# A change to a kernel

A Trainium2 kernel in raw Bass. Each change is traced through the code before it is run; then its result is given, and at the end why.

## The inputs

From the reference program:

~~~python
D_MODEL = 1024
BATCH = 1
SEQ = 512
DEPTH = 1
HEAD_DIM = 64
RWKV_HEADS = 16
RWKV_DIM = RWKV_HEADS * HEAD_DIM
DECAY_LORA = 64
AAA_LORA = 64
GATE_LORA = 160
GN_EPS = HEAD_DIM * 1e-5
RWKV_IN = 3 * RWKV_DIM + DECAY_LORA + AAA_LORA + GATE_LORA
DIL_GROUPS = ((128, 1), (512, 4), (2048, 16))
HEADS_PER_GROUP = 4
ATTN_HEADS = 3 * HEADS_PER_GROUP
ATTN_DIM = ATTN_HEADS * HEAD_DIM
ATTN_OUT_DIM = HEADS_PER_GROUP * HEAD_DIM
IN_SPLITS = (RWKV_DIM, RWKV_DIM, RWKV_DIM, DECAY_LORA, AAA_LORA, GATE_LORA,
             ATTN_DIM, ATTN_DIM, ATTN_DIM, D_MODEL, D_MODEL)
N_IN = RWKV_IN + 3 * ATTN_DIM + 2 * D_MODEL
MEM_LEN = 256
XATTN_HEADS = 4
XATTN_HEAD_DIM = D_MODEL // XATTN_HEADS
FFN_DIM = 4 * D_MODEL
NORM_EPS = 1e-6
DEPTH_2 = 2
F_WIDTH = D_MODEL
F_GROUP_DIM = 128
F_GROUPS = F_WIDTH // F_GROUP_DIM
RET_HEADS = 4
RET_DK = D_MODEL // RET_HEADS
RET_DV = D_MODEL // RET_HEADS
RET_QK = RET_HEADS * RET_DK
RET_V = RET_HEADS * RET_DV
CHUNK = 128
N_MOD = 6
def setup_inputs(seed=0):
    out = dict(first_inputs(seed))
    for name, value in second_inputs(seed + 1).items():
        if name != "x":
            out[name + "_2"] = value
    return out
def setup_inputs(seed=0):
    import zlib
    import numpy as np
    out = dict(_drawn_inputs(seed))
    spreads = {}
    factors = {'norm_mix_g': 3.945,
     'w2': 3.452,
     'a0': 4.133,
     'k_k': 5.35,
     'k_a': 3.173,
     'gn_w': 8.0,
     'gn_b': 8.0,
     'norm_x_g': 8.0,
     'norm_mem_g': 8.0,
     'norm_ffn_g': 3.089,
     'norm1_g_2': 7.319,
     'norm2_g_2': 6.045,
     'conv_b_2': 6.457,
     'final_g_2': 2.843}
    for name, (base, spread) in spreads.items():
        noise = np.random.default_rng([zlib.crc32(name.encode()), seed]).standard_normal(out[name].shape)
        drawn = base * np.exp(spread * noise) if base else spread * noise
        out[name] = __import__('jax').numpy.asarray(drawn.astype(out[name].dtype))
    for name, factor in factors.items():
        out[name] = (out[name] * factor).astype(out[name].dtype)
    return out
~~~

## The kernel

This version passes the check below. Parts that the changes do not touch are left out, as marked.

~~~python
from contextlib import ExitStack
import numpy as np
import concourse.bass as bass
from concourse import mybir
P = 128
F32 = mybir.dt.float32
F32R = mybir.dt.float32r
ALU = mybir.AluOpType
ACT = mybir.ActivationFunctionType
AX_X = mybir.AxisListType.X
D = 1024
S = 512
M = 256
KT = D // P
TC = S // P
CH = 64
NC = S // CH
# ... lines 18 to 20 left out
FF1 = 4096 // P
FF2 = 2816 // P
# ... lines 23 to 28 stand in the diff
ADA = 48
EPS = 1e-6
# ... lines 31 to 47 left out
def chunks_of(n, size=8):
    return [(a, min(size, n - a)) for a in range(0, n, size)]
class Plan:
    def __init__(self):
        self.tiles, self.stages, self.source, self.conv, self.splits, self.gates = [], {}, [], [], {}, {}
# ... lines 53 to 65 left out
        self.stages[name] = (start, len(self.tiles))
# ... lines 67 to 72 left out
        self.stages[name] = (start, len(self.tiles))
# ... lines 74 to 83 left out
        self.stages[name] = (start, len(self.tiles))
        self.gates[name] = [at[0, j] for j in range(n)], [at[1, j] for j in range(n)]
    def token_major(self, name, weight, layer, col, cols, token_tiles, src="A1"):
# ... lines 87 to 94 left out
        self.stages[name] = (start, len(self.tiles))
# ... lines 96 to 98 left out
    def place(self):
        on, uses, nxt = {}, [0] * BANKS, 0
        for t, T in enumerate(self.tiles):
# ... lines 102 to 106 left out
            T["on"] = dict(on)
# ... lines 108 to 114 stand in the diff
    for half in range(2):
# ... lines 116 to 134 left out
    p.split("x_o", "A2", 8, "mem_v")
# ... lines 136 to 142 stand in the diff
        p.split(f"hidden{c}", "A2", n, before)
# ... lines 144 to 150 stand in the diff
        for h in range(XH):
# ... lines 152 to 155 left out
        p.split(f"ret{l}", "A2", 8, f"fourier_out{l}")
# ... lines 157 to 163 stand in the diff
            p.split(f"ff{l}_{c}", "A2", n, before)
# ... lines 165 to 170 left out
def build_program(nc, plan, ap, out):
    tiles, stages, conv, splits = plan.tiles, plan.stages, plan.conv, plan.splits
    n_units = len(plan.source)
    last_block = {}
    for t, T in enumerate(tiles):
        for i, (u, _, _) in enumerate(T["blocks"]):
# ... lines 177 to 180 left out
        if i == len(tiles[t]["blocks"]) - 1:
            UNIT_FREE[u] = ("tile_done", t + 1)
# ... lines 183 to 186 left out
    with ctx:
# ... lines 188 to 190 left out
        def sem(name):
            if name not in sems:
                sems[name] = ctx.enter_context(nc.semaphore(name))
            return sems[name]
# ... lines 195 to 199 left out
        acts = {"A2": sb("act2", [P, 2, KT, S], F32R), "A1": sb("act1", [P, 2, KT, S], F32R),
                "YA": sb("act_attn", [P, 2, 2, S], F32R)}
        params = sb("params", [P, PTOTAL])
        table = sb("table", [P, TTOTAL])
        tmp = sb("tmp", [P, 2, S])
        squares = sb("squares", [P, 2, S])
        square_sum = sb("square_sum", [P, S])
# ... lines 207 to 210 left out
        banks = [ctx.enter_context(nc.psum_tensor(f"bank{i}", [P, 512], F32)) for i in range(8)]
# ... lines 212 to 224 left out
        def prm(name, j=0, n=1):
            return params[:, PCOL[name][0] + j:PCOL[name][0] + j + n]
        def tab(name):
            return table[:, TCOL[name][0]:TCOL[name][1]]
        ident, ones, heads, strict, incl, ident_c, reset = (
            tab(n) for n in ("ident", "ones", "heads", "strict", "incl", "ident_c", "reset"))
        level = tab("level").rearrange("p (l s) -> p l s", s=CH)
        H = take(KT, S)
        MERGED = take(KT, S)
# ... lines 234 to 265 left out
        PT = take(1280)
# ... lines 267 to 277 left out
        XPT = take(2, S)
# ... lines 279 to 310 left out
        mods = small[:, 0:2 * ADA]
        scaled = small[:, 2 * ADA:2 * ADA + 32]
# ... lines 313 to 315 left out
        both_gains = small[:, 2 * ADA + 72:2 * ADA + 80]
        spare = small[:, 4 * ADA - 1:4 * ADA]
        def shifts_of(l, i):
            return mods[:, ADA * l + 24 * i:ADA * l + 24 * i + KT]
# ... lines 320 to 323 left out
        def bank_of(t):
            return tiles[t]["bank"]
        def evacuated(eng, t):
            eng.wait_ge(sem(f"bank_free{bank_of(t)}"), tiles[t]["use"])
# ... lines 328 to 344 left out
                for i, (u, _, _) in enumerate(tiles[t]["blocks"]):
# ... lines 346 to 348 left out
        def tile_done(eng, t):
            eng.wait_ge(sem("tile_done"), t + 1)
# ... lines 351 to 386 left out
        def side_made(eng, name, p):
            eng.wait_ge(sem("side_made"), sum(1 for n, _ in SIDE[:SIDE_AT[name, p] + 1] if n not in ("kb", "vb")))
        def rsqrt(n):
            return stats[:, n % 2, :]
        def beside(p):
            if p + 2 < PAIRS:
                return list(range(*stages[f"rkv{p + 2}"]))
# ... lines 394 to 418 stand in the diff
            for u in range(n_units):
                k = u % RING
                n = u - first_up - AHEAD - 1
                for i in (ada_units(n) if 0 <= n < ADA_SPAN else ()):
                    if i == 0:
                        sp.wait_ge(sem("x_done"), 1)
                    if i >= 4:
                        sp.wait_ge(sem("ada_used"), i - 3)
                    sp.dma_start(ADA_W[:, i % 4, :], ap["ada"][i]).then_inc(sem(f"ada_landed{i % 4}"), 16)
                if u == 2:
                    sp.wait_ge(sem("ld_x3"), 16)
# ... lines 430 to 438 stand in the diff
            def low_weights(end):
                for u in range(done[0], min(end, n_units)):
                    k = u % RING
                    pool.wait_ge(sem("w_high"), u + 1)
                    if u >= RING:
                        unit_free(pool, u - RING)
                    for c in range(0, UNIT, UNIT // 4):
                        cols = slice(c, c + UNIT // 4)
                        ins = nc.gpsimd.tensor_tensor(w_lo[:, k, cols], w_raw[:, k, cols], w_hi[:, k, cols].bitcast(F32),
                                                      ALU.subtract)
                    ins.then_inc(sem("w_low"), 1)
# ... lines 450 to 457 stand in the diff
                x = rsqrt(r)[:, 0:cols]
                nc.gpsimd.tensor_tensor(x, x, exponent[:, 0:cols], ALU.pow).then_inc(sem("inverse_ready"), 1)
            low_weights(n_units)
# ... lines 461 to 470 stand in the diff
                    if only is not None and i != only:
                        continue
# ... lines 473 to 481 stand in the diff
                        w = T["width"]
# ... lines 483 to 486 left out
                        nc.tensor.matmul(o, xs[0], wl, start=False, stop=False)
# ... lines 488 to 502 stand in the diff
                pe.wait_ge(sem("sq_used"), s)
                if requests[0]:
                    pe.wait_ge(sem("stats_ready"), requests[0])
                for c in range(n // P):
                    cols = slice(c * P, (c + 1) * P)
                    nc.tensor.matmul(banks[5][:, c:c + 1], square_sum[:, cols], ones[:, 0:1], start=(c == 0), stop=False,
                                     skip_group_check=True)
                pe.wait_ge(sem("sq_ready"), s + 1)
                for c in range(n // P):
                    cols = slice(c * P, (c + 1) * P)
# ... lines 513 to 518 stand in the diff
                pe.wait_ge(sem("inverse_ready"), r + 1)
                for c in range(n // P):
                    for i in range(per):
                        w = P // per
                        at = first + per * c + i
                        mm = nc.tensor.matmul(bank[w * i:w * (i + 1), c * P:(c + 1) * P],
                                              rsqrt(r)[:, at:at + 1].to_broadcast([P, w]), ident,
                                              start=True, stop=True)
                mm.then_inc(sem("spread_again" if again else "spread"), 1)
# ... lines 528 to 531 left out
            def opening(name, split, count):
                together(range(stages[name][0], stages[name][0] + count), split)
            def stage(name, split, n=S, norm=None, opened=0):
                opening(name, split, opened)
                for t in range(stages[name][0] + opened, stages[name][1]):
                    tile(t, splits[split][0], n)
                if norm:
                    sum_last(norm)
                    spread(banks[4])
# ... lines 541 to 559 left out
                    pe.wait_ge(sem("low_done"), splits["n_mix"][1])
# ... lines 561 to 586 left out
                    pe.wait_ge(sem("tmp_ready"), splits["y_attn"][0] + 1)
# ... lines 588 to 801 left out
                tile(t, splits["n_mem"][0], M)
# ... lines 803 to 807 left out
                tile(stages["x_q"][0] + j, splits["n_x"][0])
# ... lines 809 to 811 left out
                    tile(x_out + j, splits["x_o"][0], only=k)
            opening("x_q", "n_x", 2)
            for hd in range(XH):
# ... lines 815 to 841 left out
                if hd:
                    pe.wait_ge(sem("tmp_ready"), splits["x_o"][0] + 2 * hd)
# ... lines 844 to 847 left out
                mm.then_inc(sem("x_y"), 1)
# ... lines 849 to 858 stand in the diff
                    k = i % ADA
# ... lines 860 to 862 left out
            for c, _ in enumerate(chunks_of(FF1)):
                for name, split in ((f"up{c}", "n_ffn"), (f"down{c}", f"hidden{c}")):
# ... lines 865 to 871 stand in the diff
                        i = t - stages["up0"][0] - 2
# ... lines 873 to 889 left out
            for l in range(LAYERS):
# ... lines 891 to 902 left out
                def fourier_tokens(j):
# ... lines 904 to 907 left out
                    if j >= 2:
                        pe.wait_ge(sem("tmp_ready"), splits[f"fourier{l}"][0] + j - 1)
# ... lines 910 to 914 left out
                    for c in range(2):
                        o = b[:, 2 * P:4 * P]
# ... lines 917 to 925 stand in the diff
                fourier_group(KT - 2)
# ... lines 927 to 939 left out
                for hd in range(XH):
# ... lines 941 to 957 left out
                        pe.wait_ge(sem("tmp_ready"), splits[f"ret{l}"][0] + 2 * hd)
# ... lines 959 to 978 left out
                    spread(banks[6])
# ... lines 980 to 991 stand in the diff
            counts = {}
            def done(ins, signal, wait=False):
                counts[signal] = counts.get(signal, 0) + 1
                ins.then_inc(sem(signal), 1)
                if wait:
                    act.wait_ge(sem(signal), counts[signal])
            def follow(t):
                T = tiles[t]
                again = T["rows"] and tiles[t + 1]["blocks"][0][0] == T["blocks"][0][0]
                last = min(max(u for u, _, _ in T["blocks"]) + (0 if again else 2), n_units - 1)
                if t == len(tiles) - 1:
                    last = n_units - 1
                cast_to(last)
# ... lines 1005 to 1012 left out
            def take_tile(t, dst, n=S, func=ACT.Copy, scale=1.0, b0=0):
                if t not in NOW[0] and t not in NOW[1] and not tiles[t]["rows"]:
                    follow(t)
                tile_done(act, t)
# ... lines 1017 to 1028 stand in the diff
                us = sorted({u for t in ts for u, _, _ in tiles[t]["blocks"]})
# ... lines 1030 to 1032 left out
            def cast_opening(name, count):
                cast_to(max(u for t in range(stages[name][0], stages[name][0] + count) for u, _, _ in tiles[t]["blocks"]))
            def highs(split, shifts=None):
                for j, q in enumerate(range(*splits[split])):
                    high(q, None if shifts is None else shifts[:, j:j + 1])
            def square(name, j, src, n=S):
                s = squares_before(name) + j
# ... lines 1040 to 1045 stand in the diff
            act.dma_start(params[:], ap["params"]).then_inc(sem("ld_params"), 16)
# ... lines 1047 to 1265 left out
            cast_to(tiles[t0]["blocks"][-1][0])
# ... lines 1267 to 1273 left out
                take_tile(stages["x_q"][0] + j, XQ[:, j, :], scale=1.0 / 16)
            x_query(0)
            x_query(1)
            for hd in range(XH):
# ... lines 1278 to 1288 left out
                for m in range(2):
                    ins = nc.scalar.copy(XPT[:, m, :], banks[m][:])
# ... lines 1291 to 1293 left out
                for d in range(2):
                    high(splits["x_o"][0] + 2 * hd + d)
# ... lines 1296 to 1308 stand in the diff
                for t in range(t0, t1):
# ... lines 1310 to 1312 left out
                    if t - t0 >= 2:
                        act.wait_ge(sem("tmp_ready"), q + t - t0 - 1)
                    nc.scalar.activation(RELU[:, i % 2, :], banks[bank_of(t)][:], ACT.Relu).then_inc(
                        sem(f"bank_free{bank_of(t)}"), 1)
# ... lines 1317 to 1320 left out
                for t in range(t0, t1):
                    follow(t)
                    if c == 3:
# ... lines 1324 to 1328 left out
                        nc.scalar.activation(scaled_squares[:, j % 2, :], H[:, j, :], ACT.Square,
# ... lines 1330 to 1336 stand in the diff
                        if KT * l + j >= 2:
# ... lines 1338 to 1359 left out
                        cast_to(tiles[t0]["blocks"][-1][0] + min(c, 2))
# ... lines 1361 to 1365 left out
                for hd in range(XH):
# ... lines 1367 to 1382 left out
                            act.wait_ge(sem("tmp_ready"), splits[f"ret{l}"][0] + 2 * hd)
# ... lines 1384 to 1399 left out
                    for d in range(2):
                        high(splits[f"ret{l}"][0] + 2 * hd + d)
# ... lines 1402 to 1415 stand in the diff
                    for j in range(n):
                        i = FF2 * l + a + j
                        for half in range(2):
                            if 2 * i + half >= 2:
                                act.wait_ge(sem("conv_done"), 2 * i + half - 1)
# ... lines 1421 to 1423 left out
                        if j:
# ... lines 1425 to 1435 stand in the diff
            V_ = nc.vector
            def do(ins, signal="vector_step", value=None):
                if value is None:
                    value = counts[signal] = counts.get(signal, 0) + 1
                ins.then_inc(sem(signal), 1)
                dve.wait_ge(sem(signal), value)
            def take_tile(t, make_op):
# ... lines 1443 to 1453 stand in the diff
                    do(V_.scalar_tensor_tensor(o, x, shift, h, ALU.add, ALU.subtract), "low_done")
            def split_all(split, make_op, shifts=None):
                q0, q1 = splits[split]
                for q in range(q0, q1):
                    make_op(q - q0, tmp[:, q % 2, :])
                    if q > q0:
                        low(q - 1, None if shifts is None else shifts[:, q - 1 - q0:q - q0])
                low(q1 - 1, None if shifts is None else shifts[:, q1 - 1 - q0:q1 - q0])
            def statistic(src, count, cols, eps):
                r = counts.get("stats_ready", 0)
                if r >= 2:
                    dve.wait_ge(sem("spread"), r - 1)
                if eps is None:
                    do(V_.tensor_scalar(rsqrt(r)[:, 0:cols], src, count, None, ALU.max), "stats_ready")
                else:
                    do(V_.tensor_scalar(rsqrt(r)[:, 0:cols], src, 1.0 / count, eps, ALU.mult, ALU.add), "stats_ready")
            def spread_out():
                dve.wait_ge(sem("spread"), counts["stats_ready"])
            def add_squares(name, j, n=S):
                s = squares_before(name) + j
                if 0 <= j < KT - 1:
# ... lines 1475 to 1480 stand in the diff
                spread_out()
            def scaled_by(dst, src, g, signal, n=S):
                do(V_.scalar_tensor_tensor(dst, src, g, banks[4][:, 0:n], ALU.mult, ALU.mult), signal)
            def add_to_h(t, j, scale=None):
                if scale is None:
                    take_tile(t, lambda b: V_.tensor_tensor(H[:, j, :], H[:, j, :], b[:], ALU.add))
                else:
                    take_tile(t, lambda b: V_.scalar_tensor_tensor(H[:, j, :], b[:], scale, H[:, j, :], ALU.mult,
                                                                   ALU.add))
# ... lines 1490 to 1544 left out
                    do(V_.tensor_copy(tmp[:, q_attn % 2, :], banks[7][:]), "tmp_ready")
# ... lines 1546 to 1550 left out
            do(V_.tensor_copy(tmp[:, (q_attn + 1) % 2, :], banks[7][:]), "tmp_ready")
# ... lines 1552 to 1579 left out
                    dve.wait_ge(sem("spread"), r - 1)
                do(V_.tensor_scalar(rsqrt(r), banks[4][:, 0:8], 1e-24, None, ALU.max), "stats_ready")
# ... lines 1582 to 1746 left out
                    do(V_.tensor_copy(tmp[:, (q + j) % 2, :], YB[:, j, :]), "tmp_ready")
# ... lines 1748 to 1770 left out
                do(V_.tensor_tensor(tmp[:, (q + j) % 2, :], MERGED[:, j, :], GATES[:, j, :], ALU.add), "tmp_ready")
# ... lines 1772 to 1791 left out
            for hd in range(XH):
# ... lines 1793 to 1802 left out
                for d in range(2):
                    q = splits["x_o"][0] + 2 * hd + d
# ... lines 1805 to 1816 stand in the diff
                    block_, k = divmod(u % ADA, KT)
                    dve.wait_ge(sem(f"ada_landed{u % 4}"), 16 * (u // 4 + 1))
                    if u >= ADA and k == 0:
                        dve.wait_ge(sem("ada_summed"), (u - ADA) // KT + 1)
# ... lines 1821 to 1830 left out
                    do(V_.tensor_tensor(d, r, r, ALU.mult), "tmp_ready")
# ... lines 1832 to 1852 left out
            dve.wait_ge(sem("sq_used"), squares_before("final") + KT)
            dve.wait_ge(sem("scaled_sq_used"), KT)
            r = counts["stats_ready"]
            dve.wait_ge(sem("spread"), r - 1)
# ... lines 1857 to 1860 left out
            do(V_.tensor_scalar(two, two, EPS, None, ALU.add), "stats_ready")
            do(V_.tensor_tensor(both_gains, scaled[:, 0:KT], prm("g_final", 0, KT), ALU.mult))
            dve.wait_ge(sem("inverse_ready"), r + 1)
            do(V_.tensor_tensor(two, two, one, ALU.mult), "both_inverses")
# ... lines 1865 to 1883 stand in the diff
                                                   ALU.mult), "final_done")
# ... lines 1885 to 1900 left out
                    do(V_.tensor_copy(d.rearrange("p (k two) -> p k two", two=2)[:, :, 1], b[:, 256:512]), "tmp_ready")
# ... lines 1902 to 1943 left out
                        do(V_.tensor_tensor(tmp[:, q % 2, :], RY[:, d, :], banks[6][:], ALU.mult), "tmp_ready")
                    for d in range(2):
                        low(splits[f"ret{l}"][0] + 2 * hd + d)
                for j0, j1 in ((0, KT - 2), (KT - 2, KT - 1), (KT - 1, KT)):
# ... lines 1948 to 1958 stand in the diff
                    t0 = stages[f"ff_in{l}_{c}"][0]
                    def gated(j, d):
# ... lines 1961 to 1969 left out
# ... lines 1970 to 1982 stand in the diff
# ... lines 1983 to 2044 left out
    for u, src in enumerate(plan.source):
# ... lines 2046 to 2090 left out
~~~

## The check

Each version is built for the chip and then run in the instruction-level simulator with its race detector on. The run must end, and the outputs must be finite and agree with the reference within bounds. A version can fail by a data race, a semaphore race, a deadlock, NaN or inf, wrong values, a read of memory that it has not written, or a refusal by the build. The simulator fills memory that was never written with NaN and refuses most reads of bytes that still belong to an earlier tile. The race detector takes semaphore waits and drains, with what follows from them, as order. Queue order serves between TensorE's matmuls and transposes, except in the row-tile case below; on another engine it does not order a compute instruction's write after an earlier compute instruction's read, whatever the distance. It also counts as data races, when nothing orders them, two engines on one PSUM bank and 32-partition quadrant, reads included; two matmuls from different row tiles of one tiling mode into one bank and quadrant; and two Pool instructions in which different Q7 cores both read or both write the same 16 partitions, the cores being counted from each operand's start partition. A wait on an engine's compute instruction covers its earlier compute instructions. Most reads of SBUF or PSUM bytes last written under another tensor's name are refused, padding included.

## Change 1, to the kernel above

~~~diff
--- before.py
+++ after.py
@@ -23,6 +23,7 @@
 LAYERS = 2
 RING = 4
 AHEAD = 2
+TAIL, W2 = 3, S // 2
 BANKS = 4
 ARENA = 21000
 UNIT = 1024
@@ -108,7 +109,12 @@
     def split(self, name, buf, n, free_after, but=0):
         self.splits[name] = (len(self.conv), len(self.conv) + n)
         for j in range(n):
-            self.conv.append((buf, j, self.stages[free_after][1] - but if free_after else 0))
+            self.conv.append((buf, j, self.stages[free_after][1] - but if free_after else 0, slice(0, S)))
+    def split_halves(self, name, buf, free_after):
+        self.splits[name] = (len(self.conv), len(self.conv) + 2 * KT)
+        for h in range(2):
+            for j in range(KT):
+                self.conv.append((buf, j, self.stages[free_after][1] if h else 0, slice(W2 * h, W2 * (h + 1))))
 def make_plan():
     p = Plan()
     p.split("n_mix", "A1", 8, None)
@@ -136,7 +142,7 @@
     p.plain("x_out", "xa_wo", 0, 0, 8, src="A2")
     for j, t in enumerate(range(p.stages["x_q"][0], p.stages["x_out"][0] + 1)):
         p.tiles[t]["bank"] = 2 + j % 2
-    p.split("n_ffn", "A1", 8, "x_q")
+    p.split_halves("n_ffn", "A1", "x_q")
     before = "x_out"
     for c, (a, n) in enumerate(chunks_of(FF1)):
         p.plain(f"up{c}", "ffn_w1", 0, P * a, n)
@@ -144,7 +150,10 @@
         p.plain(f"down{c}", "ffn_w2", 0, 0, 8, row=P * a, k=n, src="A2")
         before = f"down{c}"
     for l in range(LAYERS):
-        p.split(f"n1_{l}", "A1", 8, "up3" if l == 0 else "ff_in0_2")
+        if l == 0:
+            p.split("n1_0", "A1", 8, "up3")
+        else:
+            p.split_halves(f"n1_{l}", "A1", f"ff_in{l - 1}_2")
         p.plain(f"fourier_in{l}", "w_in_2", l, 0, 8)
         p.split(f"fourier{l}", "A2", 8, before)
         p.gated(f"fourier_out{l}", ("w_in_2", l, 5120, "A1"), ("w_fourier_2", l, 0, "A2"), 8)
@@ -157,7 +166,7 @@
         p.gated(f"ret_out{l}", ("w_in_2", l, 6144, "A1"), ("w_ret_2", l, 0, "A2"), 8)
         p.split(f"m{l}", "A1", 8, f"ret_out{l}", 2)
         p.plain(f"out{l}", "w_out_2", l, 0, 8)
-        p.split(f"n2_{l}", "A1", 8, f"out{l}")
+        p.split_halves(f"n2_{l}", "A1", f"out{l}")
         before = f"ret_out{l}"
         for c, (a, n) in enumerate(chunks_of(FF2)):
             p.pairs(f"ff_in{l}_{c}", ("ffn_up_2", l, P * a, "A1"), ("ffn_up_2", l, P * (FF2 + a), "A1"), n)
@@ -394,25 +403,39 @@
             t = stages["gate_a"][0] + 4 * (p + 2 - PAIRS)
             return list(range(t, t + 4))
         NORMS = ["mix", "mem", "x", "ffn", "final", "n2_0", "n1_1", "n2_1", "out"]
+        CLOSED = {"ffn": "x_out"}
+        for l in range(LAYERS):
+            CLOSED[f"n2_{l}"] = f"out{l}"
+            CLOSED["out" if l == LAYERS - 1 else f"n1_{l + 1}"] = f"ff_out{l}_{len(chunks_of(FF2)) - 1}"
+        FULL = KT - TAIL
         def squares_before(name):
-            return 8 * NORMS.index(name)
+            return sum(FULL + 2 * TAIL if n in CLOSED else KT for n in NORMS[:NORMS.index(name)])
+        def half_square(name, j, h):
+            return squares_before(name) + FULL + TAIL * h + j - FULL
+        def half_tile(name, j):
+            return TAIL * list(CLOSED).index(name) + j - FULL
+        def half_cols(h):
+            return slice(W2 * h, W2 * (h + 1))
+        def half_requests(name):
+            t = stages[CLOSED[name]][1] - 1
+            return [(t, TC // 2, 1), (t, TC // 2, 3)]
         REQUESTS = [(None, TC)]
         REQUESTS += [(stages["rkv0"][1] - 1, 2 * TC)]
         for p in range(PAIRS):
             last = stages[f"rkv{p + 1}"][1] - 1 if p + 1 < PAIRS else stages["gate_a"][0] + 3
             REQUESTS += [(last, 2 * TC)] * ((p > 0) + (p + 1 < PAIRS))
         REQUESTS += [(stages["gate_a"][1] - 1, 2 * TC)]
-        REQUESTS += [(stages["mix_out"][0] + 4, M // P), (stages["mem_k"][1] - 1, TC), (stages["x_out"][1] - 1, TC),
-                     (stages[f"down{len(chunks_of(FF1)) - 1}"][1] - 1, TC)]
+        REQUESTS += [(stages["mix_out"][0] + 4, M // P), (stages["mem_k"][1] - 1, TC)] + half_requests("ffn")
+        REQUESTS += [(stages[f"down{len(chunks_of(FF1)) - 1}"][1] - 1, TC)]
         REQUESTS[-1] = (REQUESTS[-1][0], 2 * TC)
         for l in range(LAYERS):
             if l:
-                REQUESTS += [(stages[f"ff_out{l - 1}_{len(chunks_of(FF2)) - 1}"][1] - 1, TC)]
+                REQUESTS += half_requests(f"n1_{l}")
             for hd in range(XH):
                 before = f"ret_k{l}_{hd + 1}" if hd + 1 < XH else f"ret_g{l}_{hd}"
                 REQUESTS += [(stages[before][1] - 1, TC)]
-            REQUESTS += [(stages[f"out{l}"][1] - 1, TC)]
-        REQUESTS += [(len(tiles) - 1, TC)]
+            REQUESTS += half_requests(f"n2_{l}")
+        REQUESTS += half_requests("out")
         @block.sync
         def _(sp):
             first_up = min(u for u, _, _ in tiles[stages["up0"][0]]["blocks"])
@@ -430,9 +453,11 @@
                 if u >= RING:
                     sp.wait_ge(sem("w_low"), u - RING + 1)
                 sp.dma_start(w_raw[:, k, :], ap["weights"][u]).then_inc(sem(f"w_landed{k}"), 16)
-            sp.wait_ge(sem("y_done"), KT)
-            sp.dma_start(out, H).then_inc(sem("stored"), 16)
-            sp.wait_ge(sem("stored"), 16)
+            pieces = [(0, 0, 4), (0, 4, 8), (1, 0, 2), (1, 2, 4), (1, 4, 6), (1, 6, 8)]
+            for h, j0, j1 in pieces:
+                sp.wait_ge(sem("y_done"), KT * h + j1)
+                sp.dma_start(out[:, j0:j1, half_cols(h)], H[:, j0:j1, half_cols(h)]).then_inc(sem("stored"), 16)
+            sp.wait_ge(sem("stored"), 16 * len(pieces))
         @block.gpsimd
         def _(pool):
             done = [0]
@@ -450,8 +475,9 @@
                 done[0] = max(done[0], min(end, n_units))
             nc.gpsimd.memset(exponent[:], -0.5).then_inc(sem("exponent_set"), 1)
             pool.wait_ge(sem("exponent_set"), 1)
-            for r, (t, cols) in enumerate(REQUESTS):
-                low_weights(max(u for u, _, _ in tiles[t]["blocks"]) + 1 + AHEAD if t is not None else AHEAD)
+            for r, (t, cols, *ahead) in enumerate(REQUESTS):
+                ahead = ahead[0] if ahead else AHEAD
+                low_weights(max(u for u, _, _ in tiles[t]["blocks"]) + 1 + ahead if t is not None else AHEAD)
                 pool.wait_ge(sem("stats_ready"), r + 1)
                 if r >= 2:
                     pool.wait_ge(sem("spread"), r - 1)
@@ -461,10 +487,14 @@
         @block.tensor
         def _(pe):
             seen = {"low": 0, "weights": 0}
-            def tile(t, first_conv, n=S, only=None):
+            def tile(t, first_conv, n=S, only=None, half=None, norm=None):
                 T = tiles[t]
-                if T["previous"] is not None and not only:
+                if T["previous"] is not None and not only and half != 1:
                     evacuated(pe, T["previous"])
+                if norm and half == 1:
+                    pe.wait_ge(sem("half_taken"), half_tile(norm, t - stages[CLOSED[norm]][0]) + 1)
+                cols = slice(0, n) if half is None else half_cols(half)
+                late = KT if conv[first_conv][3] == half_cols(0) and half != 0 else 0
                 src = acts[T["src"]]
                 dst = banks[bank_of(t)]
                 for i, (u, col, k) in enumerate(T["blocks"]):
@@ -473,9 +503,10 @@
                     if u + 1 > seen["weights"]:
                         pe.wait_ge(sem("w_low"), u + 1)
                         seen["weights"] = u + 1
-                    if first_conv + k + 1 > seen["low"]:
-                        pe.wait_ge(sem("low_done"), first_conv + k + 1)
-                        seen["low"] = first_conv + k + 1
+                    made = first_conv + late + k + 1
+                    if made > seen["low"]:
+                        pe.wait_ge(sem("low_done"), made)
+                        seen["low"] = made
                     s = u % RING
                     first, last = i == 0, i == len(T["blocks"]) - 1
                     if T["rows"]:
@@ -488,15 +519,17 @@
                         mm = nc.tensor.matmul(o, xs[1], wh, start=False, stop=last)
                     else:
                         wh, wl = w_hi[:, s, col:col + P], w_lo[:, s, col:col + P]
-                        xh, xl = src[:, 0, k, 0:n], src[:, 1, k, 0:n]
-                        o = dst[:, 0:n]
+                        xh, xl = src[:, 0, k, cols], src[:, 1, k, cols]
+                        o = dst[:, cols]
                         nc.tensor.matmul(o, wh, xh, start=first, stop=False)
                         nc.tensor.matmul(o, wh, xl, start=False, stop=False)
                         mm = nc.tensor.matmul(o, wl, xh, start=False, stop=last)
-                    if last_block[u] == (t, i) and not last:
+                    if last_block[u] == (t, i) and not last and half != 0:
                         mm.then_inc(sem("unit_used"), 1)
-                if last:
+                if last and half != 0:
                     mm.then_inc(sem("tile_done"), 1)
+                elif last and norm:
+                    mm.then_inc(sem("half_done"), 1)
             requests = [0]
             def sum_last(name, n=S):
                 s = squares_before(name) + KT - 1
@@ -513,6 +546,44 @@
                     mm = nc.tensor.matmul(banks[5][:, c:c + 1], squares[:, s % 2, cols], ones[:, 0:1], start=False,
                                           stop=True, skip_group_check=True)
                 mm.then_inc(sem("sq_used"), 1)
+            def sum_half(name, h):
+                s = half_square(name, KT - 1, h)
+                pe.wait_ge(sem("sq_used"), s)
+                pe.wait_ge(sem("stats_ready"), requests[0])
+                chunks = range(TC // 2 * h, TC // 2 * (h + 1))
+                for c in chunks:
+                    nc.tensor.matmul(banks[5][:, c:c + 1], square_sum[:, c * P:(c + 1) * P], ones[:, 0:1],
+                                     start=(c == chunks[0]), stop=False, skip_group_check=True)
+                pe.wait_ge(sem("sq_ready"), s + 1)
+                for c in chunks:
+                    mm = nc.tensor.matmul(banks[5][:, c:c + 1], squares[:, s % 2, c * P:(c + 1) * P], ones[:, 0:1],
+                                          start=False, stop=True, skip_group_check=True)
+                mm.then_inc(sem("sq_used"), 1)
+            def closing(name, split, norm, first=0):
+                t0, t1 = stages[name]
+                for t in range(t0 + first, t1 - TAIL):
+                    tile(t, splits[split][0])
+                for t in range(t1 - TAIL, t1):
+                    tile(t, splits[split][0], half=0, norm=norm)
+                tile(t1 - 3, splits[split][0], half=1, norm=norm)
+                sum_half(norm, 0)
+                tile(t1 - 2, splits[split][0], half=1, norm=norm)
+                spread(banks[4], W2)
+                tile(t1 - 1, splits[split][0], half=1, norm=norm)
+            def opening_halves(name, split, norm):
+                t0 = stages[name][0]
+                for k in range(KT):
+                    for t in (t0, t0 + 1):
+                        tile(t, splits[split][0], only=k, half=0)
+                    if k == 2:
+                        sum_half(norm, 1)
+                    if k == KT - 2:
+                        spread(banks[7], W2)
+                tile(t0 + 2, splits[split][0], half=0)
+                for k in range(KT):
+                    for t in (t0, t0 + 1):
+                        tile(t, splits[split][0], only=k, half=1)
+                tile(t0 + 2, splits[split][0], half=1)
             def spread(bank, n=S, per=1, first=0, again=False):
                 requests[0] += not again
                 r = requests[0] - 1
@@ -849,10 +920,7 @@
             x_out_blocks(2, range(6))
             for j in range(3):
                 x_out_blocks(j, range(6, KT))
-            for t in range(x_out + 3, stages["x_out"][1]):
-                tile(t, splits["x_o"][0])
-            sum_last("ffn")
-            spread(banks[4])
+            closing("x_out", "x_o", "ffn", 3)
             def modulation(b):
                 pe.wait_ge(sem("ada_used"), KT * (b + 1))
                 for i in range(KT * b, KT * (b + 1)):
@@ -865,7 +933,7 @@
                     opened = 0
                     if name == "up0":
                         opened = 3
-                        opening(name, split, opened)
+                        opening_halves(name, split, "ffn")
                     for t in range(*stages[name]):
                         if t >= stages[name][0] + opened:
                             tile(t, splits[split][0])
@@ -917,9 +985,13 @@
                         nc.tensor.matmul(o, pf[:, 2 + c, 0:P], SEQ_ODD[:, c, 0, :], start=(c == 0), stop=False)
                         mm = nc.tensor.matmul(o, pf[:, 2 + c, P:2 * P], SEQ_ODD[:, c, 1, :], start=False, stop=(c == 1))
                     mm.then_inc(sem("f_made"), 1)
-                opening(f"fourier_in{l}", f"n1_{l}", 2)
+                if l == 0:
+                    opening("fourier_in0", "n1_0", 2)
+                else:
+                    opening_halves(f"fourier_in{l}", f"n1_{l}", f"n1_{l}")
                 for j in range(2, KT):
-                    tile(t0 + j, splits[f"n1_{l}"][0])
+                    if l == 0 or j > 2:
+                        tile(t0 + j, splits[f"n1_{l}"][0])
                     fourier_group(j - 2)
                     if j >= 3:
                         fourier_tokens(j - 3)
@@ -980,12 +1052,17 @@
                     if hd + 1 < XH:
                         head_tiles(hd + 1, "v")
                 gated_stage(f"ret_out{l}", f"n1_{l}", f"ret{l}", 2)
-                stage(f"out{l}", f"m{l}", norm=f"n2_{l}")
+                closing(f"out{l}", f"m{l}", f"n2_{l}")
+                opening_halves(f"ff_in{l}_0", f"n2_{l}", f"n2_{l}")
                 for c, _ in enumerate(chunks_of(FF2)):
-                    stage(f"ff_in{l}_{c}", f"n2_{l}", opened=0 if c else 3)
-                    last = c == len(chunks_of(FF2)) - 1
-                    after = "out" if l == LAYERS - 1 else f"n1_{l + 1}"
-                    stage(f"ff_out{l}_{c}", f"ff{l}_{c}", norm=after if last else None)
+                    for t in range(stages[f"ff_in{l}_{c}"][0] + (0 if c else 3), stages[f"ff_in{l}_{c}"][1]):
+                        tile(t, splits[f"n2_{l}"][0])
+                    if c < len(chunks_of(FF2)) - 1:
+                        stage(f"ff_out{l}_{c}", f"ff{l}_{c}")
+                    else:
+                        closing(f"ff_out{l}_{c}", f"ff{l}_{c}", "out" if l == LAYERS - 1 else f"n1_{l + 1}")
+            sum_half("out", 1)
+            spread(banks[7], W2)
         @block.scalar
         def _(act):
             ahead = [0]
@@ -1017,12 +1094,13 @@
                 nc.scalar.activation(dst, banks[bank_of(t)][:, 0:n], func, scale=scale).then_inc(
                     sem(f"bank_free{bank_of(t)}"), 1)
             def high(q, shift=None, src=None):
-                buf, j, free_after = conv[q]
+                buf, j, free_after, cols = conv[q]
                 act.wait_ge(sem("tmp_ready"), q + 1)
                 if free_after:
                     tile_done(act, free_after - 1)
-                n = M if splits["n_mem"][0] <= q < splits["n_mem"][1] else S
-                o, x = acts[buf][:, 0, j, 0:n], tmp[:, q % 2, 0:n] if src is None else src
+                if splits["n_mem"][0] <= q < splits["n_mem"][1]:
+                    cols = slice(0, M)
+                o, x = acts[buf][:, 0, j, cols], tmp[:, q % 2, cols] if src is None else src
                 ins = nc.scalar.copy(o, x) if shift is None else nc.scalar.activation(o, x, ACT.Identity, bias=shift)
                 ins.then_inc(sem("high_done"), 1)
             def take_together(ts, take, ahead):
@@ -1040,6 +1118,38 @@
                 if s >= 2:
                     act.wait_ge(sem("sq_used"), s - 1)
                 nc.scalar.activation(squares[:, s % 2, 0:n], src, ACT.Square).then_inc(sem("sq_ready"), 1)
+            def square_half(name, j, h):
+                s = half_square(name, j, h)
+                if h:
+                    evacuated(act, stages[CLOSED[name]][0] + j)
+                else:
+                    act.wait_ge(sem("half_taken"), half_tile(name, j) + 1)
+                act.wait_ge(sem("sq_used"), s - 1)
+                nc.scalar.activation(squares[:, s % 2, half_cols(h)], H[:, j, half_cols(h)], ACT.Square).then_inc(
+                    sem("sq_ready"), 1)
+            def closing(name, following=None):
+                t0 = stages[CLOSED[name]][0]
+                for j in range(FULL):
+                    follow(t0 + j)
+                    evacuated(act, t0 + j)
+                    square(name, j, H[:, j, :])
+                follow(t0 + FULL)
+                for j in range(FULL, KT):
+                    square_half(name, j, 0)
+                    if following:
+                        cast_opening(following, 1)
+                for j in range(FULL, KT - 1):
+                    square_half(name, j, 1)
+                    if following:
+                        cast_opening(following, j - FULL + 2)
+            def high_halves(split, norm, following, shifts=None):
+                for i, q in enumerate(range(*splits[split])):
+                    if i == 2:
+                        square_half(norm, KT - 1, 1)
+                    if i == KT - 2:
+                        cast_opening(following, 4)
+                    high(q, None if shifts is None else shifts[:, i % KT:i % KT + 1])
+                cast_opening(following, 5)
             for i in range(4):
                 act.dma_start(H[:, 2 * i:2 * i + 2, :], ap["x"][:, 2 * i:2 * i + 2, :]).then_inc(sem(f"ld_x{i}"), 16)
             act.dma_start(table[:, 0:256], ap["table"][:, 0:256]).then_inc(sem("ld_table"), 16)
@@ -1296,13 +1406,8 @@
             t0 = stages["x_out"][0]
             act.wait_ge(sem("ld_params"), 16)
             done(nc.scalar.activation(c_act, prm("c", 0, 8), ACT.Silu), "c_ready")
-            for t in range(*stages["x_out"]):
-                follow(t)
-                evacuated(act, t)
-                square("ffn", t - t0, H[:, t - t0, :])
-            cast_opening("up0", 4)
-            highs("n_ffn")
-            cast_opening("up0", 5)
+            closing("ffn", "up0")
+            high_halves("n_ffn", "ffn", "up0")
             for c, _ in enumerate(chunks_of(FF1)):
                 q = splits[f"hidden{c}"][0]
                 t0, t1 = stages[f"up{c}"]
@@ -1330,7 +1435,10 @@
                                              scale=prm("g_final", j)).then_inc(sem("scaled_sq_ready"), 1)
             for l in range(LAYERS):
                 act.dma_start(DFT, ap["dft"]).then_inc(sem("fourier_tables"), 16)
-                highs(f"n1_{l}", shifts_of(l, 0))
+                if l == 0:
+                    highs("n1_0", shifts_of(0, 0))
+                else:
+                    high_halves(f"n1_{l}", f"n1_{l}", f"fourier_in{l}", shifts_of(l, 0))
                 t0 = stages[f"fourier_in{l}"][0]
                 for j in range(KT + 2):
                     if j < KT:
@@ -1402,14 +1510,8 @@
                 gates(plan.gates[f"ret_out{l}"][0])
                 for j in range(KT):
                     high(splits[f"m{l}"][0] + j, src=MERGED[:, j, :])
-                t0 = stages[f"out{l}"][0]
-                for t in range(*stages[f"out{l}"]):
-                    follow(t)
-                    evacuated(act, t)
-                    square(f"n2_{l}", t - t0, H[:, t - t0, :])
-                cast_opening(f"ff_in{l}_0", 4)
-                highs(f"n2_{l}", shifts_of(l, 1))
-                cast_opening(f"ff_in{l}_0", 5)
+                closing(f"n2_{l}", f"ff_in{l}_0")
+                high_halves(f"n2_{l}", f"n2_{l}", f"ff_in{l}_0", shifts_of(l, 1))
                 for c, (a, n) in enumerate(chunks_of(FF2)):
                     t0 = stages[f"ff_in{l}_{c}"][0]
                     q = splits[f"ff{l}_{c}"][0]
@@ -1425,11 +1527,14 @@
                             high(q + j - 1)
                     high(q + n - 1)
                     t0 = stages[f"ff_out{l}_{c}"][0]
-                    for t in range(t0, t0 + 8):
-                        follow(t)
-                        if c == len(chunks_of(FF2)) - 1:
-                            evacuated(act, t)
-                            square("out" if l == LAYERS - 1 else f"n1_{l + 1}", t - t0, H[:, t - t0, :])
+                    if c < len(chunks_of(FF2)) - 1:
+                        for t in range(t0, t0 + 8):
+                            follow(t)
+                    elif l < LAYERS - 1:
+                        closing(f"n1_{l + 1}", f"fourier_in{l + 1}")
+                    else:
+                        closing("out")
+                        square_half("out", KT - 1, 1)
         @block.vector
         def _(dve):
             counts = {}
@@ -1443,11 +1548,12 @@
                 tile_done(dve, t)
                 do(make_op(banks[bank_of(t)]), f"bank_free{bank_of(t)}", tiles[t]["use"])
             def low(q, shift=None, src=None):
-                buf, j, _ = conv[q]
-                n = M if splits["n_mem"][0] <= q < splits["n_mem"][1] else S
+                buf, j, _, cols = conv[q]
+                if splits["n_mem"][0] <= q < splits["n_mem"][1]:
+                    cols = slice(0, M)
                 dve.wait_ge(sem("high_done"), q + 1)
-                o, h = acts[buf][:, 1, j, 0:n], acts[buf][:, 0, j, 0:n].bitcast(F32)
-                x = tmp[:, q % 2, 0:n] if src is None else src
+                o, h = acts[buf][:, 1, j, cols], acts[buf][:, 0, j, cols].bitcast(F32)
+                x = tmp[:, q % 2, cols] if src is None else src
                 if shift is None:
                     do(V_.tensor_tensor(o, x, h, ALU.subtract), "low_done")
                 else:
@@ -1475,6 +1581,63 @@
                     dve.wait_ge(sem("sq_ready"), s + 1)
                     o, x = square_sum[:, 0:n], squares[:, s % 2, 0:n]
                     do(V_.tensor_copy(o, x) if j == 0 else V_.tensor_tensor(o, o, x, ALU.add), "sq_used", s + 1)
+            def add_half_squares(name, j, h):
+                s = half_square(name, j, h)
+                dve.wait_ge(sem("sq_ready"), s + 1)
+                o = square_sum[:, half_cols(h)]
+                do(V_.tensor_tensor(o, o, squares[:, s % 2, half_cols(h)], ALU.add), "sq_used", s + 1)
+            def half_statistic(name, h):
+                dve.wait_ge(sem("sq_used"), half_square(name, KT - 1, h) + 1)
+                statistic(banks[5][:, TC // 2 * h:TC // 2 * (h + 1)], D, TC // 2, EPS)
+            def add_half(name, j, h, scale):
+                t = stages[CLOSED[name]][0] + j
+                x, y = H[:, j, half_cols(h)], banks[bank_of(t)][:, half_cols(h)]
+                if h:
+                    tile_done(dve, t)
+                else:
+                    dve.wait_ge(sem("half_done"), half_tile(name, j) + 1)
+                ins = (V_.tensor_tensor(x, x, y, ALU.add) if scale is None else
+                       V_.scalar_tensor_tensor(x, y, scale, x, ALU.mult, ALU.add))
+                do(ins, *((f"bank_free{bank_of(t)}", tiles[t]["use"]) if h else ("half_taken", half_tile(name, j) + 1)))
+            def closing(name, scale):
+                t0 = stages[CLOSED[name]][0]
+                for j in range(FULL):
+                    if j:
+                        add_squares(name, j - 1)
+                    add_to_h(t0 + j, j, scale(j))
+                add_squares(name, FULL - 1)
+                add_half(name, FULL, 0, scale(FULL))
+                for j in range(FULL + 1, KT):
+                    add_half_squares(name, j - 1, 0)
+                    add_half(name, j, 0, scale(j))
+                half_statistic(name, 0)
+                add_half(name, FULL, 1, scale(FULL))
+                for j in range(FULL + 1, KT - 1):
+                    add_half_squares(name, j - 1, 1)
+                    add_half(name, j, 1, scale(j))
+                spread_out()
+            def last_half(name, i, scale):
+                if i == 2:
+                    add_half_squares(name, KT - 2, 1)
+                    add_half(name, KT - 1, 1, scale(KT - 1))
+                if i == 5:
+                    half_statistic(name, 1)
+                if i == KT:
+                    spread_out()
+            def half_inverse(h):
+                return banks[7 if h else 4][:, 0:W2]
+            def split_halves(split, name, scale, gain, shifts=None):
+                q0, q1 = splits[split]
+                for q in range(q0, q1 + 1):
+                    i = q - q0
+                    if q < q1:
+                        last_half(name, i, scale)
+                        h, j = divmod(i, KT)
+                        do(V_.scalar_tensor_tensor(tmp[:, q % 2, half_cols(h)], H[:, j, half_cols(h)], gain(j),
+                                                   half_inverse(h), ALU.mult, ALU.mult), "tmp_ready")
+                    if i:
+                        j = (i - 1) % KT
+                        low(q - 1, None if shifts is None else shifts[:, j:j + 1])
             def inverse_deviation(name, n=S):
                 dve.wait_ge(sem("sq_used"), squares_before(name) + KT)
                 statistic(banks[5][:, 0:n // P], D, n // P, EPS)
@@ -1805,12 +1968,9 @@
                     do(V_.tensor_copy(tmp[:, q % 2, :], banks[6 + d][:]), "tmp_ready")
                 for d in range(2):
                     low(splits["x_o"][0] + 2 * hd + d)
-            for j in range(KT):
-                add_squares("ffn", j - 1)
-                add_to_h(stages["x_out"][0] + j, j)
             do(V_.memset(spare, 0.0), "x_done")
-            inverse_deviation("ffn")
-            split_all("n_ffn", lambda j, d: scaled_by(d, H[:, j, :], prm("g_ffn", j), "tmp_ready"))
+            closing("ffn", lambda j: None)
+            split_halves("n_ffn", "ffn", lambda j: None, lambda j: prm("g_ffn", j))
             dve.wait_ge(sem("c_ready"), 1)
             def modulate(i):
                 for u in (ada_units(i) if i < ADA_SPAN else ()):
@@ -1865,19 +2025,17 @@
             for l in range(LAYERS):
                 def mod(which, j):
                     return mods[:, ADA * l + 8 * which + j:ADA * l + 8 * which + j + 1]
-                def modulated(i):
-                    def op(j, d):
-                        g = scaled[:, 16 * l + 8 * i + j:16 * l + 8 * i + j + 1]
-                        if l == 0 and i == 0:
-                            g = both_gains[:, j:j + 1]
-                        do(V_.scalar_tensor_tensor(d, H[:, j, :], g, banks[4][:], ALU.mult, ALU.mult), "tmp_ready")
-                    return op
+                def modulated(j, d):
+                    do(V_.scalar_tensor_tensor(d, H[:, j, :], both_gains[:, j:j + 1], banks[4][:], ALU.mult, ALU.mult),
+                       "tmp_ready")
+                def gain(i):
+                    return lambda j: scaled[:, 16 * l + 8 * i + j:16 * l + 8 * i + j + 1]
                 if l:
-                    inverse_deviation(f"n1_{l}")
+                    split_halves(f"n1_{l}", f"n1_{l}", lambda j: mods[:, ADA * (l - 1) + 8 * 5 + j:ADA * (l - 1) + 8 * 5 + j + 1],
+                                 gain(0), shifts_of(l, 0))
                 else:
                     spread_out()
-                split_all(f"n1_{l}", modulated(0), shifts_of(l, 0))
-                if l == 0:
+                    split_all("n1_0", modulated, shifts_of(0, 0))
                     dve.wait_ge(sem("spread_again"), 1)
                     for j in range(KT):
                         do(V_.scalar_tensor_tensor(H[:, j, :], H[:, j, :], prm("g_final", j), banks[7][:], ALU.mult,
@@ -1948,11 +2106,8 @@
                     gated_pairs(f"ret_out{l}", False, j0, j1)
                     for j in range(j0, j1):
                         low(splits[f"m{l}"][0] + j, src=MERGED[:, j, :])
-                for j in range(KT):
-                    add_squares(f"n2_{l}", j - 1)
-                    add_to_h(stages[f"out{l}"][0] + j, j, mod(2, j))
-                inverse_deviation(f"n2_{l}")
-                split_all(f"n2_{l}", modulated(1), shifts_of(l, 1))
+                closing(f"n2_{l}", lambda j: mod(2, j))
+                split_halves(f"n2_{l}", f"n2_{l}", lambda j: mod(2, j), gain(1), shifts_of(l, 1))
                 do(V_.memset(FRAW[:, :, 0:8], 0.0))
                 do(V_.memset(FRAW[:, :, 520:528], 0.0))
                 for c, (a, n_hidden) in enumerate(chunks_of(FF2)):
@@ -1970,13 +2125,16 @@
                         dve.wait_ge(sem("gelu"), i + 1)
                         do(V_.tensor_tensor(d, CONV[:, i % 2, 0, :], CONV[:, i % 2, 1, :], ALU.mult), "tmp_ready")
                     split_all(f"ff{l}_{c}", gated)
-                    for j in range(KT):
-                        if c == len(chunks_of(FF2)) - 1:
-                            add_squares("out" if l == LAYERS - 1 else f"n1_{l + 1}", j - 1)
-                        add_to_h(stages[f"ff_out{l}_{c}"][0] + j, j, mod(5, j))
-            inverse_deviation("out")
-            for j in range(KT):
-                scaled_by(H[:, j, :], H[:, j, :], prm("g_out", j), "y_done")
+                    if c == len(chunks_of(FF2)) - 1:
+                        closing("out" if l == LAYERS - 1 else f"n1_{l + 1}", lambda j: mod(5, j))
+                    else:
+                        for j in range(KT):
+                            add_to_h(stages[f"ff_out{l}_{c}"][0] + j, j, mod(5, j))
+            for i in range(2 * KT):
+                last_half("out", i, lambda j: mod(5, j))
+                h, j = divmod(i, KT)
+                x = H[:, j, half_cols(h)]
+                do(V_.scalar_tensor_tensor(x, x, prm("g_out", j), half_inverse(h), ALU.mult, ALU.mult), "y_done")
 def constant_arrays():
     f = np.float32
     i = np.arange(P)
~~~

### Trace

1. Hunks in order.
- Constants `TAIL, W2 = 3, S // 2`: 3 and 256.
- `split`, `split_halves`, `make_plan`: `conv` entries gain a column slice. `n_ffn`, `n1_1` and `n2_l` become 16 entries, 8 per half.
- `CLOSED`, `half_square`, `half_tile`, `REQUESTS`: new numbering, two requests of two columns per closed norm.
- SP: output in six pieces on `stored`. Pool: per-request `ahead`.
- PE: half tiles, `half_done`/`half_taken`, `sum_half` on bank 5, `closing`, `opening_halves`, spreads into banks 4 and 7.
- ACT: `square_half`, `closing`, `high_halves`. DVE: `add_half`, `half_statistic`, `split_halves`, `last_half`. `x_done` moves before the x_out adds.

2. Counting of squares. With base b, FULL = 5, a closed norm uses b..b+4 whole, b+5..b+7 for half 0 and b+8..b+10 for half 1, which is `FULL + 2 * TAIL` = 11. DVE raises `sq_used` to b+7, PE's `sum_half(0)` waits for b+7 and makes b+8. DVE's `half_statistic(0)` waits for b+8 before `add_half_squares(5, 1)` makes b+9, then b+10. PE waits for b+10 and makes b+11. Every increment from one engine follows a wait on the other's, so no value is ambiguous. ACT's slot `s % 2` is guarded by `sq_used >= s - 1`, which says s-2 is used.

3. Does half 1 of a tail tile collide with DVE on the same bank? PE's half 1 begins with `pe.wait_ge(sem("half_taken"), ...)`, and DVE raises it on the add that read half 0. After half 1, DVE waits on `tile_done`. `list(CLOSED)` is ffn, n2_0, n1_1, n2_1, out, the order of execution, so `half_tile` runs 0..14 without gaps.

4. Does `start=True` of half 1 spoil half 0? The Trainium skill's PSUM page says `first_mm` clears written bits over the whole bank, not data. Half 0 has issued its last block before half 1 starts in that bank, in `closing` and in `opening_halves`, so no open sum is lost. In `sum_half` the first chunk clears; the second finds its bit clear and overwrites; the `squares` matmuls then add. Half 1 clears bits again, and columns 0 and 1 have already been read because PE waits `stats_ready >= requests[0]`, raised past half 0 by `spread(banks[4], W2)`.

5. PE against DVE in `closing`. PE: half 0 of tiles 5, 6, 7; half 1 of 5; `sum_half(0)`; half 1 of 6; spread; half 1 of 7. DVE adds 5, 6, 7 for half 0, taking squares 5 and 6 in between, then the statistic, then half 1 of 5 and 6, then `spread_out`. Tile 6 half 1 needs only `half_taken`; spread needs Pool. No item waits on a later one of the other engine. For x_out, `first=3` gives whole tiles 3 and 4 only.

6. Weights while three tiles stay open. Let u be the stage's last unit. Request h0 asks Pool for units to u+1, whose slot was u-3; where each tile fills one unit, that is tile 4, already finished. ACT casts it by `cast_opening(following, 1)` after the first half square. Request h1 goes to u+3, whose slot was u-1: tile 6's half 1, issued before the spread. ACT's counts 2 and 3 come after half-1 squares 5 and 6, which wait for the same tiles.

If ff_out's 6-block tiles pack densely, 48 blocks make units 0 to 5. Unit 3 ends in tile 5 and unit 4 in tile 6, and `half != 0` lets `unit_used` rise once each, in that order. Three resident units fit RING = 4. The packing lines themselves are left out.

7. `opening_halves` and `split_halves`. First trip: DVE writes tmp q0, q0+1, `low(q0)`. At i = 2 it adds square 6 and tile 7 half 1; ACT at i = 2 squares it after `high(q0+1)`. PE at k = 2 needs `low_done` q0+3, made at DVE i = 3, and then sums. DVE i = 5 takes the statistic. PE at k = 6 needs q0+7, made at DVE i = 7; then the spread lets DVE pass i = 8, which makes q0+8 for k = 7. Half 1 uses `late = 8`, so k = 7 needs q0+16, made by the extra trip i = 16. ACT's `cast_opening(following, 5)` comes after all highs, so it cannot hold them back. This chain advances.

8. Half-0 entries carry `free_after` 0: may `high` overwrite A1 still being read? The sharpest case is n2, where `out{l}` itself reads A1. ACT has passed `square_half(7, 0)`, which waited for `half_taken` of tile 7; DVE raised that after `half_done` of tile 7. The five whole tiles and all three half-0 passes are then complete, and remaining half-1 passes read columns 256:512 only. Half-1 entries wait for `tile_done` of the last tile. For n_ffn and n1_1 the A1 readers precede the closing stage altogether. PE's half-0 opening reads 0:256 while ACT and DVE write 256:512, disjoint bytes. Full tiles later use `late = KT`, so they wait for both halves.

9. Banks 4, 5 and 7. Bank 4 is read by DVE for i < 8, bank 7 for i >= 8, each after `spread_out`. The next tenants of bank 7 follow half 1 of the opening, which needs the last low, and DVE has read bank 7 before it. `spread` with n = 256 uses statistic columns 0 and 1, which is where both halves store theirs. Each instruction has one PSUM input, legal on VectorE.

10. tmp. Slot q % 2 is rewritten after `low(q-2)`, which waited `high_done`. Entries q0 and q0+1 follow the lows of the previous split.

11. `x_done` now comes before the x_out adds. By then DVE has copied the last head from banks 6 and 7 and done the lows, so the attention matmuls are finished; x_out reads A2 and weights. ADA_W's placement is left out, but no x_out operand shown lies in the arena apart from H. DFT's load for layer 1 can now precede the half-1 pass of tile 7 of ff_out, which likewise reads A2 and weights; the gating that used scratch preceded it through `half_taken`.

12. The output. `last_half("out", i)` follows the same schedule, with PE's final `sum_half` and spread after the last tile and ACT's last `square_half` after closing. H[:, j, 0:256] is overwritten only after its square was read, since the sum waited for it. SP waits `8 * h + j1`, and only the full total of 96 on `stored` is tested, so sharing that semaphore is harmless.

13. Requests: two per closed norm in REQUESTS, in PE's `requests` and in DVE's `stats_ready`, in the same order. `statistic` waits `spread >= r - 1` before reusing a slot. Both unpackings of `conv` in `high` and `low` are updated; any in omitted lines cannot be seen.

14. Weighing. No fault was found. The riskiest access is the half-0 write of A1 in n2 while `out{l}` still runs its half-1 passes; `act.wait_ge(sem("half_taken"), half_tile(name, j) + 1)` closes it. What remains uncertain is unit packing, bank placement and arena layout. The forecast is that the version passes.

Verdict before the run: it passes the check (chance of passing: 77 in 100).

### Result

The version deadlocked.

~~~text
DeadlockException: Deadlock detected!
simulate(): machine quiescent with 21 timeline(s) still parked — deadlock:
  Core 0: PL is stuck at I-4125 (EventSemaphore, just before kernel.py:472): w_high (Sem115) is 470 and must be 
~~~

## Trying a fix

Pool (PL) is parked in `low_weights`, just before its subtract: `w_high` is 470 and the demanded value is cut off, so units 0 to 469 are cast and unit 470 is not. A rough weight count puts that unit at the program's tail, likely in or just behind the last ff_out stage. The old ACT loop called `follow(t)` for all eight tiles, and at `t == len(tiles) - 1` it cast up to `n_units - 1`. The new ACT `closing` stops at `follow(t0 + FULL)` and relies on `cast_opening(following, ...)`; `closing("out")` has no following stage, so nothing casts later units. Pool's out requests still ask for them before the inverse that PE's spread needs. The repair tried here restores those casts in `closing`, without holding back the half-0 squares. The other closings pass a following stage.

~~~diff
--- before.py
+++ after.py
@@ -1137,6 +1137,7 @@
                 for j in range(FULL, KT):
                     square_half(name, j, 0)
-                    if following:
-                        cast_opening(following, 1)
+                    cast_opening(following or CLOSED[name], 1 if following else KT)
+                if not following:
+                    follow(t0 + KT - 1)
                 for j in range(FULL, KT - 1):
                     square_half(name, j, 1)
~~~

`follow(t0 + KT - 1)` casts every unit up to `n_units - 1`, so Pool's wait ends. This cast comes after all half-0 squares; a slot it waits for is freed by half-1 passes that need no later square from ACT. The risk is the left-out packing: if tile 5 plus two already reached the end, ACT is parked for another reason and this patch changes nothing. Chance of passing: 57 in 100.

The patched version passed the check.

The run confirms that ACT's missing tail casts were the fault; the patched version was not run on a chip. It is a cure that keeps the half passes. ACT may now wait for a slot before the half-1 squares of the output norm. The `cast_opening` and `follow` hunks were not run apart, so neither is proven alone. That unit 470 lies at the tail was a guess at left-out packing; the run bears it out, since the patch changes only what ACT does in the output norm's `closing`.

## Why change 1 failed

The deciding rule comes from the code: every unit that Pool awaits must be cast by ACT, in an instruction that does not itself depend on Pool having passed that wait. Which of Pool's calls of `low_weights` was parked, the one before a statistic or the final one, the cut message does not show. Before the change, `follow` on the last tile met it. That units exist past the last tile's own is inferred, since the packing is unprinted. The Trainium skill's page on debugging hangs lists unsatisfiable semaphore waits as a cause, so a chip would hang too (not run).

The trace in hindsight. Step 6 checked Pool's look-ahead only where a `following` stage exists: "ACT casts it by `cast_opening(following, 1)`". The output norm has none, so for it that sentence is false. Step 12 then said that `last_half("out", i)` "follows the same schedule", and step 13 counted requests without their third field. It was assumed that ACT still casts every unit.

The printed code gave reason to doubt it. The special case `if t == len(tiles) - 1: last = n_units - 1` would add nothing for a plain last tile unless units lie more than two past its own, and `low_weights(n_units)` needs them all.

Step 6's dense count of units 0 to 5 covered only the stage's own blocks; it did not compare the last unit that ACT casts with `n_units - 1`. Step 14's closing claim, that no fault was found, falls with it.

To carry over. When a change replaces a loop that also issues look-ahead work, trace the last stage, where there is no following stage, and compare the highest unit each producer makes with the highest each consumer waits for. A special case for the last index may mark work that nothing else does; check that the new code still does it.
